# Transformer block: retention, stick-breaking attention and a gated feed-forward layer

A Trainium2 kernel in Tile, and a series of changes to it. Each change is traced through the code, then its result is given.

The kernel normalizes and transposes the tokens, runs gated attention and retention, then a gated feed-forward layer; float32 operands of the products are split into a high and a low part, most of them multiplied by three matmuls, and several large products use seven half-size products in place of eight. The last stage makes two passes over the `NPF` = 11 blocks of `w_ffn_out`: the first accumulates products 0, 2, 3 and 4 in PSUM, the second products 1, 6 and 5 in the order `[6, 7, 8, 9, 10, 5, 4, 3, 2, 1, 0]`. `weights` loads a block, forms its sums on GpSimd and VectorE and splits them on ScalarE and VectorE; `gate_sums` forms the sums of the activations on GpSimd and `gate_split` splits them. Blocks 6 to 10 are kept in SBUF between the passes, and their first-pass sums go to `x` tiles of pool `g0p`, which has two slots shared with `gh0`, `gl0`, `gh1` and `gl1`. Tracked reads and writes, tile slots and the calls of `keep_in_program_order` set the order.

## The inputs

The reference program's inputs, by name, type and shape:

~~~text
x: float32 [1, 512, 1024]
meta_tokens: float32 [16, 1024]
w_in: float32 [1, 1024, 11264]
w_ret_out: float32 [1, 2048, 1024]
w_sb_out: float32 [1, 1024, 1024]
w_out: float32 [1, 1024, 1024]
w_ffn_in: float32 [1, 1024, 5632]
w_ffn_out: float32 [1, 2816, 1024]
norm_mix_pre: float32 [1, 1024]
norm_mix_post: float32 [1, 1024]
norm_ffn_pre: float32 [1, 1024]
norm_ffn_post: float32 [1, 1024]
~~~

## The kernel

This version passes the check below. Parts that the changes do not touch are left out, as marked.

~~~python
from contextlib import ExitStack
import numpy as np
import concourse.bass as bass
import concourse.tile as tile
from concourse import mybir
from concourse.masks import make_identity
from concourse._compat import with_exitstack
F32 = mybir.dt.float32
F32R = mybir.dt.float32r
AF = mybir.ActivationFunctionType
ALU = mybir.AluOpType
PSUM = bass.MemoryType.PSUM
P = 128
NM = 16
T = 512
L = NM + T
NT = T // P
D = 1024
KD = D // P
RH, DK, DV = 4, 256, 512
SH, DH = 16, 64
FF = 2816
NF = FF // P
O_RQ, O_RK, O_RV, O_RG = 0, 1024, 2048, 4096
O_SQ, O_SK, O_SV, O_GA, O_GB = 6144, 7168, 8192, 9216, 10240
LS = "left"
RS = "right"
# ... lines 28 to 46 left out
):
# ... lines 48 to 51 left out
    ps_p = ctx.enter_context(tc.tile_pool(name="ps_p", bufs=2, space=PSUM))
    ps_b = ctx.enter_context(tc.tile_pool(name="ps_b", bufs=2, space=PSUM))
    ps_ac = ctx.enter_context(ExitStack())
    ps_a = ps_ac.enter_context(tc.tile_pool(name="ps_a", bufs=2, space=PSUM))
    def bank_p():
        return ps_p.tile([P, 512], F32, tag="p", name="pp")
    def bank_a():
        return ps_a.tile([P, 2, 512], F32, tag="a", name="pa")
    def bank_b():
        return ps_b.tile([P, 512], F32, tag="b", name="pb")
    cst = ctx.enter_context(tc.tile_pool(name="cst", bufs=1, side=LS, reuse_waits="tile"))
    wraw = ctx.enter_context(tc.tile_pool(name="wraw", bufs=2, side=LS, reuse_waits="tile"))
    wun = ctx.enter_context(tc.tile_pool(name="wun", bufs=5, side=LS, reuse_waits="tile"))
    ident = cst.tile([P, P], F32, name="ident")
    make_identity(nc, ident)
    nhalf = cst.tile([P, 1], F32, name="nhalf")
    nc.vector.memset(nhalf, -0.5)
    pinned = [False]
    def keep(ins):
        return tc.keep_in_program_order(ins) if pinned[0] else ins
    def mm(*args, **kw):
        return keep(nc.tensor.matmul(*args, **kw))
    def turned(dst, src, idn):
        return keep(nc.tensor.transpose(dst, src, idn))
    def lo_of(lo, src, hi):
        nc.vector.tensor_tensor(lo, src, hi.bitcast(F32), op=ALU.subtract)
    def split(hi, lo, src):
        nc.scalar.activation(hi, src, AF.Copy)
        lo_of(lo, src, hi)
    def load_units(src, kn, cn, views, wun=wun):
        raw = wraw.tile([P, kn, cn], F32, tag="raw", name="raw")
        nc.sync.dma_start(raw, src.rearrange("(k p) c -> p k c", p=P))
        res = []
        for ks, kl, cs, cl in views:
            wh = wun.tile([P, kl, cl], F32R, tag="wh", name="wh")
            wl = wun.tile([P, kl, cl], F32R, tag="wl", name="wl")
            split(wh, wl, raw[:, ks : ks + kl, cs : cs + cl])
            res.append((wh, wl))
        return res
    def feat_units(src, kn=KD):
        cn = src.shape[1]
        return load_units(src, kn, cn, [(0, kn, c, P) for c in range(0, cn, P)])
    def feat_mm(dst, unit, xh, xl, kn=KD):
        wh, wl = unit
        for k in range(kn):
            mm(dst, wh[:, k, :], xh(k), start=(k == 0), stop=False)
            mm(dst, wh[:, k, :], xl(k), start=False, stop=False)
            mm(dst, wl[:, k, :], xh(k), start=False, stop=(k == kn - 1))
    def tok_mm(dst, units, xh, xl, first=True, last=True, k0=0):
        n = sum(u[0].shape[1] for u in units)
        i = 0
        for wh, wl in units:
            for kk in range(wh.shape[1]):
                k = k0 + i
                mm(dst, xh(k), wh[:, kk, :], start=(first and i == 0), stop=False)
                mm(dst, xh(k), wl[:, kk, :], start=False, stop=False)
                i += 1
                mm(dst, xl(k), wh[:, kk, :], start=False, stop=(last and i == n))
    def rstd_of(dst, ss, eps, scale, n=P):
        nc.vector.tensor_scalar(dst, ss, scale, eps, op0=ALU.mult, op1=ALU.add)
        nc.gpsimd.tensor_tensor(dst, dst, nhalf[:n], op=ALU.pow)
    H, KH = T // 2, KD // 2
    class Tokens:
        def __init__(self, xT, xL, off):
            self.xT, self.xL, self.off, self.sums = xT, xL, off, {}
        def quarter(self, i, j):
            k, t = slice(KH * i, KH * (i + 1)), slice(self.off + H * j, self.off + H * (j + 1))
            return self.xT[:, k, t], self.xL[:, k, t]
        def combine(self, pool, temps):
            f32 = lambda b: (b[0].bitcast(F32), b[1].bitcast(F32))
            b11, b12, b21, b22 = [f32(self.quarter(i, j)) for i in range(2) for j in range(2)]
            t1, t2, t3, t4, u1, u3 = temps
            def differ(eng, dst, p, q, tmp):
                eng.tensor_tensor(dst, p[0], q[0], op=ALU.subtract)
                eng.tensor_tensor(tmp, p[1], q[1], op=ALU.subtract)
                eng.tensor_tensor(dst, dst, tmp, op=ALU.add)
            def less(eng, dst, p, t):
                eng.tensor_tensor(dst, p[0], t, op=ALU.subtract)
                eng.tensor_tensor(dst, dst, p[1], op=ALU.add)
# ... lines 131 to 134 left out
            for n, t in ((2, t2), (3, t3), (1, t1), (4, t4)):
                th = pool.tile([P, KH, H], F32R, name=f"th{n}", bufs=1)
                tl = pool.tile([P, KH, H], F32R, name=f"tl{n}", bufs=1)
                split(th, tl, t)
                self.sums[n] = (th, tl)
        def operand(self, name):
            h, l = self.quarter(int(name[1]) - 1, int(name[2]) - 1) if name[0] == "b" else self.sums[int(name[1])]
            return (lambda k: h[:, k, :]), (lambda k: l[:, k, :])
    PRODUCTS = [("a11", "b11"), ("a12", "b21"), ("s2", "t2"), ("s3", "t3"), ("s1", "t1"), ("s4", "b22"), ("a22", "t4")]
    def wun_split(v):
        wh = wun.tile([P, v.shape[1], v.shape[2]], F32R, tag="wh", name="wh")
        wl = wun.tile([P, v.shape[1], v.shape[2]], F32R, tag="wl", name="wl")
        split(wh, wl, v)
        return wh, wl
    def feat_quarters(src, sums):
        raw = wraw.tile([P, KD, 2 * P], F32, tag="raw", name="raw")
# ... lines 151 to 153 left out
        x = sums.tile([P, KD, P], F32, tag="st", name="st")
        y = sums.tile([P, KD, P], F32, tag="st", name="st")
# ... lines 156 to 164 left out
    def tok_quarters(src, sums):
        raws = []
        for i in range(2):
            raw = wraw.tile([P, KH, 512], F32, tag="raw", name="raw")
# ... lines 169 to 172 left out
        x = sums.tile([P, KH, 256], F32, tag="st", name="st")
        y = sums.tile([P, KH, 256], F32, tag="st", name="st")
# ... lines 175 to 203 left out
    def feat_seven(u, tok, ub):
        def product(n, dst):
            a, b = PRODUCTS[n]
            feat_mm(dst, u[a], *tok.operand(b), KH)
        one = iter([bank_p, bank_p, lambda: bank_a()[:, 0, :]])
        seven(product, lambda: next(one)()[:, :H], lambda: bank_b().rearrange("p (a b) -> p a b", a=2), ub)
    def tok_seven(u, tok, ub):
        def product(n, dst):
            a, b = PRODUCTS[n]
            xh, xl = tok.operand(b)
            wh, wl = u[a]
            for s in range(2):
                ts_ = slice(s * P, (s + 1) * P)
                tok_mm(dst[:, s * 256 : (s + 1) * 256], [(wh, wl)], lambda k: xh(k)[:, ts_], lambda k: xl(k)[:, ts_])
        one = iter([bank_p, bank_p, bank_b])
        seven(product, lambda: next(one)(), bank_a, ub)
    hpool = ctx.enter_context(ExitStack())
    hn = hpool.enter_context(tc.tile_pool(name="hn", bufs=1, side=LS, reuse_waits="tile"))
    hT = hn.tile([P, KD, L], F32R, name="hT")
    hL = hn.tile([P, KD, L], F32R, name="hL")
    xm = hn.tile([P, KD, 48], F32R, name="xm")
    def xtok(k):
        return hT[:, k, NM:]
    def ltok(k):
        return hL[:, k, NM:]
    def meta_mm(dst, units):
        i = 0
        n = sum(u[0].shape[1] for u in units)
        for wh, wl in units:
            for kk in range(wh.shape[1]):
                mm(dst, xm[:, i, :], wh[:, kk, :], start=(i == 0), stop=False)
                i += 1
                mm(dst, xm[:, i - 1, :], wl[:, kk, :], start=False, stop=(i == n))
    mspc = ExitStack()
    msp = mspc.enter_context(tc.tile_pool(name="msp", bufs=1, side=RS, reuse_waits="tile"))
    mS = msp.tile([P, KD, T], F32, name="mS")
    NGE = 3
    gae = msp.tile([P, NGE, T], F32, name="gae")
    s2y = ExitStack()
    ypool = s2y.enter_context(tc.tile_pool(name="ypool", bufs=1, side=RS, reuse_waits="tile"))
    ysb = ypool.tile([P, KD, T], F32, name="ysb")
    class Work:
        def __init__(self):
            self.items, self.cur, self.units = [], None, {}
        def add(self, load, steps):
            self.items.append((load, steps))
        def step(self):
            while True:
                if self.cur is None:
# ... lines 253 to 257 left out
                    self.cur = steps(self.units.pop(id(load)))
                    if self.items and id(self.items[0][0]) not in self.units:
                        self.units[id(self.items[0][0])] = self.items[0][0]()
                try:
# ... lines 262 to 264 left out
        def drain(self):
            while self.step():
                pass
# ... lines 268 to 279 left out
    def feat_steps(dst, unit, xh, xl, kn=KD):
        wh, wl = unit
        for k in range(kn):
            mm(dst, wh[:, k, :], xh(k), start=(k == 0), stop=False)
            mm(dst, wh[:, k, :], xl(k), start=False, stop=False)
            mm(dst, wl[:, k, :], xh(k), start=False, stop=(k == kn - 1))
            yield 3 * xh(k).shape[-1]
# ... lines 287 to 296 left out
    with tc.tile_pool(name="s2", bufs=2, side=RS, reuse_waits="tile") as s2:
        mask = s2.tile([P, L], F32, name="mask", bufs=1)
        nc.gpsimd.memset(mask, 0.0)
        nc.gpsimd.affine_select(mask[:, T - P + NM :], mask[:, T - P + NM :], [[-1, P]], ALU.is_gt, 1.0, base=0, channel_multiplier=1)
        NS = 3
        sms = []
        ams = []
        vms = []
        for i in range(NS):
            t = s2.tile([P, L + 2], F32, name=f"sm{i}", bufs=1)
            nc.gpsimd.memset(t[:, L : L + 2], 1.0)
            sms.append(t)
        for i in range(2):
            am = s2.tile([48, T], F32R, name=f"am{i}", bufs=1)
            nc.gpsimd.memset(am.bitcast(F32), 0.0)
            ams.append(am)
            vm = s2.tile([48, 4, P], F32R, name=f"vm{i}", bufs=1)
            nc.gpsimd.memset(vm.bitcast(F32), 0.0)
            vms.append(vm)
        vts = {}
        class Values:
            def __init__(self, c):
                self.c = c
            def load(self):
                c = self.c
                src = w_in[:, O_SV + 256 * c : O_SV + 256 * (c + 1)]
                self.vt = vts[c] = s2.tile([P, NT, 4, P], F32R, tag="vt", name="vt")
                self.units = load_units(src, KD, 256, [(0, 4, 0, 256), (4, 4, 0, 256)])
            def part(self, js):
                vt = self.vt
                for j in js:
                    ps = bank_p()[:, :256]
                    t0 = NM + j * P
                    yield from tok_steps(ps, self.units, lambda k: hT[:, k, t0 : t0 + P], lambda k: hL[:, k, t0 : t0 + P])
                    pv = ps.rearrange("p (h d) -> p h d", h=4)
                    split(vt[:, j, :, 0:DH], vt[:, j, :, DH:], pv)
            def tail(self, bank=bank_p):
# ... lines 334 to 341 left out
                vs = s2.tile([NM, 256], F32, tag="vs", name="vs", bufs=1)
                nc.scalar.activation(vs, ps[32:48], AF.Copy)
                nc.vector.tensor_tensor(vs, ps[0:16], vs, op=ALU.add)
                vv = vs.rearrange("p (h d) -> p h d", h=4)
                vm = vms[self.c % 2]
                split(vm[0:16, :, 0:DH], vm[0:16, :, DH:], vv)
                nc.scalar.activation(vm[32:48, :, :], vm[0:16, :, :].bitcast(F32), AF.Copy)
            def first(self):
                return (self.load, lambda _: self.part((0, 1)))
            def second(self):
                def steps(_):
                    yield from self.part((2, 3))
                    yield from self.tail()
                return (lambda: None, steps)
        qks = {}
        flat = lambda t: t.rearrange("p a b -> p (a b)")
        def qk_work(work, p):
            def q_load():
                return feat_units(w_in[:, O_SQ + P * p : O_SQ + P * (p + 1)])
            def q_steps(us):
                ps = bank_p()
                yield from feat_steps(ps, us[0], xtok, ltok)
                qa = s2.tile([P, T], F32R, tag="qa", name="qa")
                qb = s2.tile([P, T], F32R, tag="qb", name="qb")
# ... lines 366 to 370 left out
            def k_load():
                return feat_units(w_in[:, O_SK + P * p : O_SK + P * (p + 1)])
            def k_steps(us):
                ka = s2.tile([P, 2, 264], F32R, tag="ka", name="ka")
                kb = s2.tile([P, 2, 264], F32R, tag="kb", name="kb")
                kl = s2.tile([P, 2, 264], F32R, tag="kl", name="kl")
# ... lines 377 to 389 left out
        def gate_work(work, off, f, dst):
            def load():
                return feat_units(w_in[:, off + P * f : off + P * (f + 1)])
            def steps(us):
                ps = bank_p()
                yield from feat_steps(ps, us[0], xtok, ltok)
                nc.scalar.activation(dst, ps, AF.Sigmoid)
            work.add(load, steps)
        cnt = [0]
        def score(p, hd, i):
            qs, kd, kl = qks[p]
            q, kk = qs[hd], kd[hd]
            hs = slice(0, 64) if hd == 0 else slice(64, 128)
            n = NM + (i + 1) * P
            r0 = L - n
            ts_ = slice(i * P, (i + 1) * P)
            z = bank_a()
            if n > 512:
# ... lines 408 to 412 left out
                o3 = lambda t: t.rearrange("p (a b) -> p a b", a=2)
            else:
                zv = z[:, 0, :n]
                mm(zv, q[:, ts_], kk[:, :n], start=True, stop=False)
# ... lines 417 to 421 left out
            sp = s2.tile([P, n], F32, tag=f"sp{i}", name="sp", bufs=2)
            nc.scalar.activation(o3(sp), zv, AF.Sigmoid, scale=0.125)
            rev = sm[:, r0:L][:, ::-1]
            nc.vector.tensor_tensor_scan(rev, rev, mask[:, r0:][:, ::-1], 1.0, op0=ALU.mult, op1=ALU.max)
            nc.gpsimd.affine_select(sp[:, n - P : n], sp[:, n - P : n], [[-1, P]], ALU.is_gt, 0.0, base=0, channel_multiplier=1)
            nc.vector.tensor_tensor(sp, sp, sm[:, r0 + 1 : L + 1], op=ALU.mult)
            return sp
        def turn_meta(hd, att):
            am = ams[hd]
            pt = bank_b()
            for i in range(NT):
                turned(pt[:NM, i * P : (i + 1) * P], att[i][:, 0:NM], ident)
            nc.scalar.activation(am[0:16, :], pt[:NM, :], AF.Copy)
            lo_of(am[32:48, :], pt[:NM, :], am[0:16, :])
        def turn(j, att):
            w = T - j * P
            pt = bank_b()
            for i in range(j, NT):
                turned(pt[:, (i - j) * P : (i - j + 1) * P], att[i][:, NM + j * P : NM + (j + 1) * P], ident)
            ah = s2.tile([P, w], F32R, tag=f"ah{j}", name="ah", bufs=1 + (j > 1))
            al = s2.tile([P, w], F32R, tag=f"al{j}", name="al", bufs=1 + (j > 1))
            split(ah, al, pt[:, :w])
            return ah, al
        def values(p, hd, aT):
            hl = (2 * p + hd) % 4
            vt, vm, am = vts[p // 2], vms[(p // 2) % 2], ams[hd]
            y = bank_b()
            mm(y, vm[:, hl, :], am, start=True, stop=False)
            for n, j in enumerate((3, 2, 1, 0)):
                for t in range(2):
                    mm(y[:, j * P :], vt[:, j, hl, :], aT[j][t], start=False, stop=(n == NT - 1 and t == 1))
            a, b = (slice(0, 64), slice(64, 128)) if hd == 0 else (slice(64, 128), slice(0, 64))
            nc.scalar.activation(ysb[a, p, :], y[b], AF.Copy)
            nc.vector.tensor_tensor(ysb[a, p, :], y[a], ysb[a, p, :], op=ALU.add)
        def pair(p):
            att = ({}, {})
            aT = ({}, {})
            def z(hd, i):
                att[hd][i] = score(p, hd, i)
            def t(hd, j):
                aT[hd][j] = turn(j, att[hd])
            def tm(hd, j):
                turn_meta(hd, att[hd])
            def pv(hd, j):
                values(p, hd, aT[hd])
            def nop(hd, j):
                pass
# ... lines 469 to 473 left out
            ]
            head = [(3.0, nop, 0, 0)] if p == 0 else []
            return [(w, lambda fn=fn, hd=hd, i=i: fn(hd, i)) for w, fn, hd, i in head + seq]
        NPAIR = SH // 2
        grow = s2.tile([KD, P], F32, name="grow", bufs=1)
        gcol = s2.tile([P, KD], F32, name="gcol", bufs=1)
# ... lines 480 to 482 left out
        def xload(i):
            if i == NT:
                nc.sync.dma_start(xts[i][:NM], meta)
            else:
                nc.sync.dma_start(xts[i], x[i * P : (i + 1) * P, :])
        def innorm(i):
            n = NM if i == NT else P
            c0 = 0 if i == NT else NM + i * P
            xt = xts[i]
            junk = mS[:, 2 * (i % 3) : 2 * (i % 3) + 2, :].rearrange("p a b -> p (a b)")
            ss = cst.tile([P, 1], F32, name=f"ss{i}")
            nc.scalar.activation(junk[:n], xt[:n], AF.Square, accum_out=ss[:n])
            rstd_of(ss[:n], ss[:n], 1e-6, 1.0 / D, n)
            for j in range(2):
                hx = s2.tile([P, 512], F32, tag=("qa", "qb")[j], name="hx")
                cs = slice(512 * j, 512 * (j + 1))
                nc.vector.scalar_tensor_tensor(hx[:n], xt[:n, cs], ss[:n], gps[:n, j, :], op0=ALU.mult, op1=ALU.mult)
                pt = bank_b().rearrange("p (a b) -> p a b", a=4)
                for a in range(4):
# ... lines 502 to 534 left out
        half = None
        pinned[0] = True
        for p in range(NPAIR):
            work = Work()
# ... lines 539 to 552 left out
            if p == NPAIR - 1:
                for f in range(NGE):
                    gate_work(work, O_GA, f, gae[:, f, :])
                    cols += KD * 3 * T if f + 1 < NGE else 0
            merge(pair(p), work, cols)
            work.drain()
    pinned[0] = False
    tpc = ExitStack()
    tpool = tpc.enter_context(tc.tile_pool(name="tpool", bufs=1, side=LS, reuse_waits="tile"))
    spill = ctx.enter_context(tc.tile_pool(name="spill", bufs=1, space=bass.MemoryType.DRAM))
    mS_d = spill.tile([P, KD, T], F32, name="mS_d")
    ga_d = spill.tile([P, NGE, T], F32, name="ga_d")
    nc.sync.dma_start(ga_d, gae)
    tokens = Tokens(hT, hL, NM)
    with tc.tile_pool(name="s3", bufs=1, side=RS, reuse_waits="tile") as s3:
        yh = s3.tile([P, KD, T], F32R, name="yh")
        yl = s3.tile([P, KD, T], F32R, name="yl")
        for k in range(KD):
            split(yh[:, k, :], yl[:, k, :], ysb[:, k, :])
        tokens.combine(tpool, [s3.tile([P, KH, H], F32, name=f"tt{i}") for i in range(6)])
        for f2 in range(4):
            us = feat_units(w_sb_out[:, 256 * f2 : 256 * (f2 + 1)])
            for e, u in enumerate(us):
                f = 2 * f2 + e
                ps = bank_p()
                feat_mm(ps, u, lambda k: yh[:, k, :], lambda k: yl[:, k, :])
                nc.vector.tensor_tensor(mS[:, f, :], ps, mS[:, f, :], op=ALU.mult)
                if e == 1:
                    nc.sync.dma_start(mS_d[:, f - 1 : f + 1, :], mS[:, f - 1 : f + 1, :])
# ... lines 582 to 584 left out
    RT = 3
    s4 = s4c.enter_context(tc.tile_pool(name="s4", bufs=2, side=RS, reuse_waits="tile"))
    cosT = s4.tile([P, L], F32, name="cosT", bufs=1)
    sinT = s4.tile([P, L], F32, name="sinT", bufs=1)
    nc.scalar.dma_start(cosT, rot[0])
    nc.scalar.dma_start(sinT, rot[1])
    xm2 = s4.tile([P, KH, 48], F32R, name="xm2", bufs=1)
    nc.vector.memset(xm2[:, :, 16:32].bitcast(F32), 0.0)
    xd = s4.tile([P, L], F32, tag="rt", name="xd", bufs=RT)[:, : 2 * KH * NM].rearrange("p (a b c) -> p a b c", a=2, b=KH)
    for i, t in enumerate((hT, hL)):
        nc.vector.tensor_tensor(xd[:, i], t[:, KH:KD, 0:NM].bitcast(F32), t[:, 0:KH, 0:NM].bitcast(F32), op=ALU.subtract)
    nc.vector.tensor_tensor(xd[:, 0], xd[:, 0], xd[:, 1], op=ALU.add)
    split(xm2[:, :, 0:16], xm2[:, :, 32:48], xd[:, 0])
    acc = s4.tile([P, KD, T], F32, name="acc", bufs=1)
    rvm = s4.tile([80, DV], F32R, name="rvm", bufs=1)
    nc.vector.memset(rvm.bitcast(F32), 0.0)
    smt = s4.tile([80, T], F32R, name="smt", bufs=1)
    nc.vector.memset(smt.bitcast(F32), 0.0)
    def tok_units(src, wun=wun):
        us = []
        kt = src.shape[0] // P
        for k in range(0, kt, 4):
            kn = min(4, kt - k)
            us += load_units(src[k * P : (k + kn) * P, :], kn, 512, [(q, 2, 0, 512) for q in range(0, kn, 2)], wun)
        return us
    def rv_proj(h):
        u = tok_quarters(w_in[:, O_RV + DV * h : O_RV + DV * (h + 1)], s4)
        ub = s4.tile([P, 4, 512], F32, tag="ub", name="ub", bufs=1)
        tok_seven(u, tokens, ub)
        ps = bank_b()[:48]
        for c, ws in ((0, ((xm[:, 0:KH], u["a11"]), (xm[:, KH:KD], u["a12"]))), (1, ((xm[:, 0:KH], u["s1"]), (xm2, u["a22"])))):
            cs = slice(256 * c, 256 * (c + 1))
            for i, (m, w) in enumerate(ws):
                for k in range(KH):
                    for j in range(2):
                        mm(ps[:, cs], m[:, k, :], w[j][:, k, :], start=(i + j + k == 0), stop=(i == 1 and j == 1 and k == KH - 1))
        vh = s4.tile([P, NT, DV], F32R, tag="vh", name="vh", bufs=1)
        vl = s4.tile([P, NT, DV], F32R, tag="vl", name="vl", bufs=1)
# ... lines 623 to 626 left out
        vs = s4.tile([P, L], F32, tag="rt", name="vs", bufs=RT)[:NM, :DV]
# ... lines 628 to 632 left out
    def rotate(x1, x2, c, s, shp, hl):
        def tmp():
            t = s4.tile([P, L], F32, tag="rt", name="rt", bufs=RT)
            return shp(t)
        t1, t2 = tmp(), tmp()
        nc.vector.tensor_tensor(t1, x1, c, op=ALU.mult)
        nc.vector.tensor_tensor(t2, x2, s, op=ALU.mult)
        nc.vector.tensor_tensor(t1, t1, t2, op=ALU.subtract)
        split(*hl[0], t1)
        t3, t4 = tmp(), tmp()
        nc.vector.tensor_tensor(t3, x1, s, op=ALU.mult)
        nc.vector.tensor_tensor(t4, x2, c, op=ALU.mult)
        nc.vector.tensor_tensor(t3, t3, t4, op=ALU.add)
        split(*hl[1], t3)
    def qk_tile():
        return s4.tile([P, L], F32R, tag="qk", name="qk", bufs=8)
    def ret_qk(h):
        uq = feat_quarters(w_in[:, O_RQ + DK * h : O_RQ + DK * (h + 1)], s4)
        pq = s4.tile([P, 4, H], F32, tag="ub", name="pq", bufs=1)
# ... lines 652 to 668 left out
    def ret_scores(h, q, k):
        st = []
        dec = s4.tile([P, L], F32, tag="dec", name="dec", bufs=1)
# ... lines 672 to 678 left out
        tm = s4.tile([P, T], F32, tag="rt", name="tm", bufs=RT)
        nc.vector.tensor_tensor(tm[:NM], pb[:NM], dec[0:NM, NM:], op=ALU.mult)
        split(smt[0:16, :], smt[32:48, :], tm[:NM])
        nc.scalar.activation(smt[64:80, :], smt[0:16, :].bitcast(F32), AF.Copy)
        for j in range(NT):
# ... lines 684 to 690 left out
            tm = s4.tile([P, T], F32, tag="rt", name="tm", bufs=RT)
            nc.vector.tensor_tensor(tm[:, :w], pb[:, :w], dec[:, :w], op=ALU.mult)
            sh = s4.tile([P, w], F32R, tag=f"sh{j}", name="sh", bufs=1)
            sl = s4.tile([P, w], F32R, tag=f"sl{j}", name="sl", bufs=1)
# ... lines 695 to 697 left out
    def ret_pv(h, st, vts, us, gts):
        for i in range(NT):
# ... lines 700 to 708 left out
            stt = s4.tile([P, 6], F32, tag="bn", name="bn")
            nc.vector.bn_stats(stt, y)
            mv = s4.tile([P, 2], F32, tag="mv", name="mv")
            nc.vector.bn_aggr(mv, stt)
            rs = s4.tile([P, 1], F32, tag="rs", name="rs")
            rstd_of(rs, mv[:, 1:2], 1e-5, 1.0)
            yn = s4.tile([P, DV], F32, tag="rt", name="yn", bufs=RT)
            nc.vector.tensor_scalar(yn, y, mv[:, 0:1], rs, op0=ALU.subtract, op1=ALU.mult)
            nc.vector.tensor_tensor(gts[i], yn, gts[i], op=ALU.mult)
    def ret_gate(u):
        ub = s4.tile([P, 4, 512], F32, tag="ub", name="ub", bufs=1)
        tok_seven(u, tokens, ub)
        g = s4.tile([P, NT, DV], F32, tag="g", name="g", bufs=1)
        for q in range(4):
            c, t = q // 2, q % 2
            dst = g[:, 2 * t : 2 * t + 2, 256 * c : 256 * (c + 1)]
            nc.scalar.activation(dst, ub[:, q, :].rearrange("p (a b) -> p a b", a=2), AF.Silu)
        return [g[:, i, :] for i in range(NT)]
# ... lines 727 to 746 left out
    def first(f, ps):
        nc.scalar.activation(acc[:, f, :], ps, AF.Copy)
    def add(f, ps):
        nc.vector.tensor_tensor(acc[:, f, :], ps, acc[:, f, :], op=ALU.add)
    vts = rv_proj(0)
    for h in range(RH):
# ... lines 753 to 758 left out
        if h + 1 < RH:
            vts = rv_proj(h + 1)
            ret_out(h, yT, first if h == 0 else add)
        else:
            gall = [s4.tile([P, 4, T], F32, tag=t, name="ga", bufs=1) for t in ("vh", "vl")]
            ga = [gall[f // 4][:, f % 4, :] for f in range(KD)]
            base = []
            for f in range(0, KD, 2):
                mb = s4.tile([P, 2, T], F32, tag="st", name="mb")
                nc.sync.dma_start(mb, mS_d[:, f : f + 2, :])
                base += [mb[:, 0, :], mb[:, 1, :]]
                def gate(f):
                    nc.vector.tensor_tensor(acc[:, f, :], acc[:, f, :], ga[f], op=ALU.mult)
                    nc.vector.tensor_tensor(acc[:, f, :], acc[:, f, :], base[f], op=ALU.add)
                for e in range(f, f + 2):
                    if e < NGE:
                        nc.sync.dma_start(ga[e], ga_d[:, e, :])
                    else:
                        (u,) = feat_units(w_in[:, O_GA + P * e : O_GA + P * (e + 1)])
                        ps = bank_p()
# ... lines 779 to 781 left out
            def merge(f, ps):
                t = s4.tile([P, L], F32, tag="rt", name="mg", bufs=RT)[:, :T]
                nc.vector.tensor_tensor(t, ps, ga[f], op=ALU.mult)
                nc.vector.tensor_tensor(t, t, acc[:, f, :], op=ALU.add)
                split(hT[:, f, NM:], hL[:, f, NM:], t)
# ... lines 787 to 789 left out
    s6 = ctx.enter_context(tc.tile_pool(name="s6", bufs=1, side=RS, reuse_waits="tile"))
    h2 = s6.tile([P, NT, D], F32, name="h2")
    s6c = ExitStack()
    sst = s6c.enter_context(tc.tile_pool(name="sst", bufs=2, side=RS, reuse_waits="tile"))
    n2 = s6c.enter_context(tc.tile_pool(name="n2", bufs=1, side=RS, reuse_waits="tile"))
    nT = n2.tile([P, KD, T], F32R, name="nT")
    nL = n2.tile([P, KD, T], F32R, name="nL")
    with tc.tile_pool(name="s6w", bufs=4, side=RS, reuse_waits="tile") as s6w, tc.tile_pool(
        name="s6t", bufs=2, side=RS, reuse_waits="tile"
    ) as s6t:
        gpost = s6t.tile([P, D], F32, name="gpost", bufs=1)
        gffn = s6t.tile([P, D], F32, name="gffn", bufs=1)
# ... lines 802 to 806 left out
        def col(name):
            return s6t.tile([P, 1], F32, tag=name, name=name, bufs=4)
        st = {}
        def out_half(i, c):
            t0 = NM + i * P
            if c == 0:
                st[i] = (s6t.tile([P, D], F32, tag="mix", name="mix", bufs=3), [col("sc0"), col("sc1")])
            mix, sc = st[i]
            cs = slice(512 * c, 512 * (c + 1))
            ps = bank_b() if i < 2 and c == 0 else bank_p()
            tok_mm(ps, us[c], lambda k: hT[:, k, t0 : t0 + P], lambda k: hL[:, k, t0 : t0 + P])
            sq = s6t.tile([P, 512], F32, tag="sq", name="sq")
            nc.scalar.activation(sq, ps, AF.Square, accum_out=sc[c])
            nc.vector.tensor_tensor(mix[:, cs], ps, gpost[:, cs], op=ALU.mult)
        def norms(i):
            mix, sc = st[i]
# ... lines 823 to 826 left out
            for c in range(2):
                cs = slice(512 * c, 512 * (c + 1))
                nc.vector.scalar_tensor_tensor(h2[:, i, cs], mix[:, cs], rs, h2[:, i, cs], op0=ALU.mult, op1=ALU.add)
                sq = s6t.tile([P, 512], F32, tag="sq", name="sq")
                nc.scalar.activation(sq, h2[:, i, cs], AF.Square, accum_out=sq2[c])
# ... lines 832 to 834 left out
            for c in range(2):
                cs = slice(512 * c, 512 * (c + 1))
                nc.vector.scalar_tensor_tensor(mix[:, cs], h2[:, i, cs], r2, gffn[:, cs], op0=ALU.mult, op1=ALU.mult)
        def turn2(i):
            mix, _ = st[i]
            for j in range(2):
                pt = bank_b().rearrange("p (a b) -> p a b", a=4)
                for a in range(4):
                    c = (4 * j + a) * P
                    turned(pt[:, a, :], mix[:, c : c + P], ident)
                ks = slice(4 * j, 4 * j + 4)
                split(nT[:, ks, i * P : (i + 1) * P], nL[:, ks, i * P : (i + 1) * P], pt)
        def ffn_units(f2):
            return [feat_units(w_ffn_in[:, o + 256 * f2 : o + 256 * (f2 + 1)]) for o in (0, FF)]
# ... lines 849 to 857 left out
        def begin(f, b, cs):
            feat_mm(early[f][:, b, cs], ffn0[b][f], lambda k: nT[:, k, cs], lambda k: nL[:, k, cs])
        begin(0, 0, slice(0, 3 * P)), begin(0, 1, slice(0, 3 * P))
        for f, b in begun:
            begin(f, b, slice(3 * P, T))
    hpool.close()
    gp = ctx.enter_context(tc.tile_pool(name="gp", bufs=1, side=LS, reuse_waits="tile"))
    NPF, NTA = NF // 2, 3
    gt = gp.tile([P, NPF, 4, H], F32, name="gt")
    tqa = gp.tile([P, NTA, 3, H], F32, name="tqa")
    tqs = {k: tqa[:, k] for k in range(NTA)}
    def gate_sums(k, eng=nc.gpsimd):
        b11, b12, b21, b22 = [gt[:, k, i, :] for i in range(4)]
        t2, t3, t4 = [tqs[k][:, i, :] for i in range(3)]
        sub = lambda d, p, q: keep2(eng.tensor_tensor(d, p, q, op=ALU.subtract))
        sub(t3, b22, b12)
        sub(b12, b12, b11)
        sub(t2, b22, b12)
        sub(t4, b21, t2)
    def keep2(ins):
        return tc.keep_in_program_order(ins)
    ntok = Tokens(nT, nL, 0)
    with tc.tile_pool(name="s7", bufs=2, side=RS, reuse_waits="tile") as s7:
        for f2 in range(NF // 2):
            if f2 == 0:
                ua, ub_ = ffn0
                for e in range(2):
                    f = 2 * f2 + e
                    ps = early[f] if f < 1 else bank_a()
                    for b, u in ((0, ua[e]), (1, ub_[e])):
                        if (f, b) not in begun:
                            feat_mm(ps[:, b, :], u, lambda k: nT[:, k, :], lambda k: nL[:, k, :])
                    s = s7.tile([P, T], F32, tag="ub", name="s")
                    nc.scalar.activation(s, ps[:, 0, :], AF.Silu)
                    nc.vector.tensor_tensor(gt[:, f2, 2 * e : 2 * e + 2, :], *[v.rearrange("p (t n) -> p t n", t=2) for v in (ps[:, 1, :], s)], op=ALU.mult)
                ntok.combine(s7, [gt[:, r] for r in range(NPF - 6, NPF)])
                continue
            ua, ub_ = [feat_quarters(w_ffn_in[:, o + 256 * f2 : o + 256 * (f2 + 1)], sst) for o in (0, FF)]
            qa, qb = [s7.tile([P, 4, H], F32, tag="ub", name="ub") for _ in range(2)]
            feat_seven(ua, ntok, qa)
            nc.scalar.activation(qa, qa, AF.Silu)
            feat_seven(ub_, ntok, qb)
            nc.vector.tensor_tensor(gt[:, f2], qb, qa, op=ALU.mult)
            if f2 - 1 < NTA:
                gate_sums(f2 - 1)
    s6c.close()
    g0p = ctx.enter_context(tc.tile_pool(name="g0p", bufs=2, side=RS, reuse_waits="tile"))
    g0 = [g0p.tile([P, 4, H], F32R, tag="x", name=n) for n in ("gh0", "gl0")]
    ps_ac.close()
    ps_c = ctx.enter_context(tc.tile_pool(name="ps_c", bufs=4, space=PSUM))
    def bank_c():
        return ps_c.tile([P, 512], F32, tag="c", name="pc")
    KEPT = NPF - 5
    POOLS = (0,1,2,8,9,10)
    SLOTS = ("wgwsswgwssw", "gwsswg")
    with tc.tile_pool(name="s8", bufs=2, side=RS, reuse_waits="tile") as s8:
        gfin = s8.tile([P, D], F32, name="gfin", bufs=1)
        nc.scalar.dma_start(gfin, g_ffn_post.to_broadcast([P, D]))
        fo = s8.tile([P, NT, D], F32, name="fo", bufs=1)
        tqb = s8.tile([P, NPF - NTA, 3, H], F32, name="tqb", bufs=1)
        for k in range(NTA, NPF):
            tqs[k] = tqb[:, k - NTA]
        def col(name):
            return s8.tile([P, 1], F32, tag=name, name=name, bufs=NT)
        part = [[] for _ in range(NT)]
        def square(i, cs):
            sc = col(f"s{len(part[i])}")
            part[i].append(sc)
            sq = s8.tile([P, 512], F32, tag="sq", name="sq")
            nc.scalar.activation(sq[:, : cs.stop - cs.start], fo[:, i, cs], AF.Square, accum_out=sc)
        def gained(i, cs, eng=nc.gpsimd):
            ins = eng.tensor_tensor(fo[:, i, cs], fo[:, i, cs], gfin[:, cs], op=ALU.mult)
            if pinned[0]:
                keep2(ins)
        def rms(i):
            ss, rs = part[i][0], col("rs")
            for o in part[i][1:]:
                nc.vector.tensor_tensor(ss, ss, o, op=ALU.add)
            nc.vector.tensor_scalar(rs, ss, 1.0 / D, 1e-6, op0=ALU.mult, op1=ALU.add)
            keep2(nc.gpsimd.tensor_tensor(rs, rs, nhalf, op=ALU.pow))
            return rs
        def fin(i, rs):
            for c in range(2):
                cs = slice(512 * c, 512 * (c + 1))
                nc.vector.scalar_tensor_tensor(fo[:, i, cs], fo[:, i, cs], rs, h2[:, i, cs], op0=ALU.mult, op1=ALU.add)
                nc.sync.dma_start(out[i * P : (i + 1) * P, cs], fo[:, i, cs])
        raws, gs, ws = {}, {}, {}
        def gate_split(k, b):
            if b == 1 and k == orders[1][-1]:
                g0[:] = [g0p.tile([P, 4, H], F32R, tag="x", name=n) for n in ("gh1", "gl1")]
            parts = (((gt[:, k, 0:2], (0, 4)), (tqs[k][:, 0:2], (2, 3))), ((gt[:, k, 2:4], (1, 5)), (tqs[k][:, 2:3], (6,))))
            for i, (src, ms) in enumerate(parts[b]):
                n = len(ms)
                pool = (s8, gp)[(b * NPF + orders[b].index(k)) % 2]
                if k == orders[0][0] and b == 0 or k == orders[1][-1] and b == 1:
                    gh, gl = [g[:, 2 * i : 2 * i + 2] for g in g0]
                else:
                    gh = pool.tile([P, 2, H], F32R, tag="gh", name="gh", bufs=2)
                    gl = pool.tile([P, 2, H], F32R, tag="gl", name="gl", bufs=2)
                split(gh[:, :n], gl[:, :n], src)
                for j, m in enumerate(ms):
                    gs[k, m] = gh[:, j, :], gl[:, j, :]
        def weights(k, b):
            kept = k >= KEPT
            if b == 0 or not kept:
                slot = SLOTS[b][k]
                if slot == "w":
                    raw = wraw.tile([P, 4, 512], F32, tag="raw", name="raw")
                elif slot == "g":
                    raw = gp.tile([P, 4, 512], F32, tag="rawg", name="rawg")
                else:
                    raw = s8.tile([P, 4, 512], F32, tag="raws", name="raws", bufs=2)
                src = w_ffn_out[2 * k * P : 2 * (k + 1) * P, :].rearrange("(k p) c -> p k c", p=P)
                nc.sync.dma_start(raw.rearrange("p (k a) c -> p k (a c)", k=2), src)
                raws[k] = raw
            raw = raws[k]
            a11, a21, a12, a22 = [raw[:, i, :] for i in range(4)]
            at = lambda u, i: (u[0][:, i, :], u[1][:, i, :])
            tt = lambda d, p, q, op: keep2(nc.gpsimd.tensor_tensor(d, p, q, op=op))
            vv = lambda d, p, q, op: nc.vector.tensor_tensor(d, p, q, op=op)
            if b == 0:
                x = g0p.tile([P, 2, 512], F32, tag="x", name="x") if kept else raw[:, 2:4, :]
                s1, s2 = x[:, 0, :], x[:, 1, :]
                tt(s1, a21, a22, ALU.add)
                vv(a21, a11, a21, ALU.subtract)
                (tt if k in POOLS else vv)(s2, a22, a21, ALU.subtract)
                u, v = wun_split(raw[:, 0:2, :]), wun_split(x)
                ws.setdefault(k, {}).update({0: at(u, 0), 3: at(u, 1), 4: at(v, 0), 2: at(v, 1)})
            else:
                u = wun_split(raw[:, 2:4, :])
                if not kept:
                    vv(a21, a11, a21, ALU.subtract)
                tt(a21, a22, a21, ALU.subtract)
                tt(a11, a12, a21, ALU.subtract)
                v = wun_split(raw[:, 0:1, :])
                ws[k].update({1: at(u, 0), 6: at(u, 1), 5: at(v, 0)})
        def product(n, k, start, stop, ss=(0, 1)):
            (xh, xl), (wh, wl) = gs[k, n], ws[k][n]
            for s in ss:
                ts_ = slice(s * P, (s + 1) * P)
                for dst, cs in ps[n][s]:
                    mm(dst, xh[:, ts_], wh[:, cs], start=start, stop=False)
                    mm(dst, xh[:, ts_], wl[:, cs], start=False, stop=False)
                    mm(dst, xl[:, ts_], wh[:, cs], start=False, stop=stop)
        full = slice(0, 512)
        AHEAD = 2
        orders = [list(range(NPF)), list(range(KEPT, NPF)) + list(range(KEPT))[::-1]]
        for b in range(2):
            order = orders[b]
            prods = ((0, 2, 3, 4), (1, 6, 5))[b]
            ps = {n: [[(f(), full)] for _ in range(2)] for n, f in zip(prods, (bank_p, bank_b, bank_c, bank_c))}
# ... lines 1009 to 1011 left out
            TAIL = 1 if b == 0 else 2
            for n, k in enumerate(order):
                if b == 0 or n >= AHEAD:
                    weights(k, b)
                    gate_split(k, b)
                if b == 0 and NTA <= k + 2 < NPF:
                    gate_sums(k + 2)
                if b == 1 and n >= NPF - 3:
                    product(1, k, False, n == NPF - 1)
                    product(6, k, False, n == NPF - 1)
                elif n < NPF - TAIL:
                    for m in prods:
                        product(m, k, n == 0, False)
            rest = order[NPF - TAIL :]
            pinned[0] = b == 1
            def finish(n, ss=(0, 1)):
                for k in rest:
                    product(n, k, False, k == rest[-1], ss)
            one = lambda n, s: ps[n][s][0][0]
            q = lambda c, t, s: fo[:, 2 * t + s, 512 * c : 512 * (c + 1)]
            plus = lambda d, p, o: nc.vector.tensor_tensor(d, p, o, op=ALU.add)
            c0, c1 = slice(0, 512), slice(512, 1024)
            if b == 0:
                finish(0)
                for k in orders[1][:AHEAD]:
                    weights(k, 1)
                gate_split(orders[1][0], 1)
                for s in range(2):
                    nc.scalar.activation(q(0, 0, s), one(0, s), AF.Copy)
                for n, dst, src in ((2, (0, 1), (0, 0)), (3, (1, 0), (0, 1)), (4, (1, 1), (1, 0)), (4, (0, 1), (0, 1))):
                    if dst != src:
                        finish(n)
                    if dst == (1, 1):
                        gate_split(orders[1][1], 1)
                    for s in range(2):
                        plus(q(*dst, s), one(n, s), q(*src, s))
                        if dst == (1, 1):
                            square(2 + s, c1)
                            gained(2 + s, c1)
            else:
                product(5, order[-3], False, False)
                for n, c, cs in ((1, 0, c0), (6, 1, c1)):
# ... lines 1054 to 1066 left out
                for s in range(2):
                    for d, cs in ps[5][s]:
                        plus(fo[:, 2 + s, cs], d, fo[:, 2 + s, cs])
                        square(2 + s, cs)
                        gained(2 + s, cs, nc.vector)
                for s in range(2):
                    fin(2 + s, rms(2 + s))
_INS = [
# ... lines 1075 to 1077 left out
_OUTS = [((1, T, D), "float32")]
def _tables():
    half = DK // 2
    inv = 10000.0 ** (-np.arange(half, dtype=np.float64) / half)
    inv = inv.astype(np.float32)
    ang = (inv[:, None] * np.arange(L, dtype=np.float32)[None, :]).astype(np.float32).astype(np.float64)
    rot = np.stack([np.cos(ang), np.sin(ang)]).astype(np.float32)
    lg = np.log1p(-(2.0 ** (-5.0 - np.arange(RH, dtype=np.float64))))
    diff = np.arange(L)[None, :] - np.arange(P)[:, None]
    dec = np.where(diff >= 0, np.exp(lg[:, None, None] * np.maximum(diff, 0)[None]), 0.0) * DK**-0.5
    return rot, dec.astype(np.float32)
def kernel(**inputs):
# ... lines 1090 to 1097 left out
    for name, a in given:
        arrays[f"in_{name}_dram"] = a
        args.append(nc.dram_tensor(f"in_{name}_dram", a.shape, _mybir.dt.from_np(a.dtype), kind="ExternalInput").ap())
    for i, (shape, dtype) in enumerate(_OUTS):
        dt = _mybir.dt.from_np(np.dtype(dtype))
        args.append(nc.dram_tensor(f"out_{i}_dram", shape, dt, kind="ExternalOutput").ap())
# ... lines 1104 to 1108 left out
~~~

## The check

Each version is built for the chip and then run in the instruction-level simulator with its race detector on. The run must end, and the outputs must be finite and agree with the reference within bounds. A version can fail by a data race (a PSUM bank conflict among them), a semaphore race, a deadlock, NaN or inf, wrong values, a read of memory that it has not written, or a refusal by the build. The simulator fills memory that was never written with NaN and refuses most reads of bytes that still belong to an earlier tile. Tile gives a tile its slot at its first write; tiles of one tag take their slots in the order in which the code first writes them, while other ready work may be reordered; a deadlock over slots is found when the kernel is built.

## Change 1, to the kernel above

~~~diff
--- before.py
+++ after.py
@@ -908,7 +908,7 @@
     def bank_c():
         return ps_c.tile([P, 512], F32, tag="c", name="pc")
     KEPT = NPF - 5
-    POOLS = (0,1,2,8,9,10)
+    POOLS = (0,1,2)
     SLOTS = ("wgwsswgwssw", "gwsswg")
     with tc.tile_pool(name="s8", bufs=2, side=RS, reuse_waits="tile") as s8:
         gfin = s8.tile([P, D], F32, name="gfin", bufs=1)
@@ -957,6 +957,10 @@
                 split(gh[:, :n], gl[:, :n], src)
                 for j, m in enumerate(ms):
                     gs[k, m] = gh[:, j, :], gl[:, j, :]
+        def last_sums(k):
+            a11, s3, a12, a22 = [raws[k][:, i, :] for i in range(4)]
+            keep2(nc.gpsimd.tensor_tensor(s3, a22, s3, op=ALU.subtract))
+            keep2(nc.gpsimd.tensor_tensor(a11, a12, s3, op=ALU.subtract))
         def weights(k, b):
             kept = k >= KEPT
             if b == 0 or not kept:
@@ -1016,6 +1020,8 @@
                     gate_split(k, b)
                 if b == 0 and NTA <= k + 2 < NPF:
                     gate_sums(k + 2)
+                if b == 0 and k > KEPT:
+                    last_sums(k - 1)
                 if b == 1 and n >= NPF - 3:
                     product(1, k, False, n == NPF - 1)
                     product(6, k, False, n == NPF - 1)
@@ -1033,6 +1039,7 @@
             c0, c1 = slice(0, 512), slice(512, 1024)
             if b == 0:
                 finish(0)
+                last_sums(NPF - 1)
                 for k in orders[1][:AHEAD]:
                     weights(k, 1)
                 gate_split(orders[1][0], 1)
~~~

The change drops 8, 9 and 10 from `POOLS` and adds `last_sums`, which rewrites two quarters of a kept `raws[k]` on GpSimd during the first pass. Two things are to be checked: whether each kept `raws[k]` has its `a21` and `a11` differences applied exactly once before the second pass splits them, and whether `last_sums` writes only after the first pass's `wun_split` has read `raw[:, 0:2, :]`.

The loop calls `last_sums(k - 1)` when `k > KEPT`, so for blocks 6 to 9, and `last_sums(NPF - 1)` adds block 10: once for each of the five kept blocks. `weights(k, 1)` is unchanged. For a kept block it skips the load and the `vv` line and still runs `tt(a21, a22, a21, ALU.subtract)` and `tt(a11, a12, a21, ALU.subtract)`.

Let d be the difference that the first pass leaves in `a21`. `last_sums` turns it into `a22 - d`; the second pass turns that into `a22 - (a22 - d)`, which is d again. `a11` then becomes `a12 - d`, where `a12 - (a22 - d)` is wanted. The differences are applied twice.

At the second place, `last_sums(k - 1)` is written after `weights(k - 1, 0)`, so its writes wait for both reads by `wun_split(raw[:, 0:2, :])`. That order holds. The fault stays arithmetic: `wun_split(raw[:, 0:1, :])` puts the wrong `a11` into `ws[k][5]`, and product 5 adds five wrong blocks of eleven into `fo[:, 2 + s, cs]`.

Verdict: it gives wrong values.

Result: the version gave wrong values.

~~~text
output 0 (1, 512, 1024): relative error 4.374e-01 (under 2e-2 is asked for); farthest at (0, 349, 21): -5.122466087341309 for 20.582656860351562
~~~

## Change 2, to the kernel above

~~~diff
--- before.py
+++ after.py
@@ -908,7 +908,7 @@
     def bank_c():
         return ps_c.tile([P, 512], F32, tag="c", name="pc")
     KEPT = NPF - 5
-    POOLS = (0,1,2,8,9,10)
+    POOLS = range(11)
     SLOTS = ("wgwsswgwssw", "gwsswg")
     with tc.tile_pool(name="s8", bufs=2, side=RS, reuse_waits="tile") as s8:
         gfin = s8.tile([P, D], F32, name="gfin", bufs=1)
@@ -926,9 +926,7 @@
             sq = s8.tile([P, 512], F32, tag="sq", name="sq")
             nc.scalar.activation(sq[:, : cs.stop - cs.start], fo[:, i, cs], AF.Square, accum_out=sc)
         def gained(i, cs, eng=nc.gpsimd):
-            ins = eng.tensor_tensor(fo[:, i, cs], fo[:, i, cs], gfin[:, cs], op=ALU.mult)
-            if pinned[0]:
-                keep2(ins)
+            keep2(eng.tensor_tensor(fo[:, i, cs], fo[:, i, cs], gfin[:, cs], op=ALU.mult))
         def rms(i):
             ss, rs = part[i][0], col("rs")
             for o in part[i][1:]:
~~~

The change computes every first-pass `s2` on GpSimd and makes `gained` keep its instruction in program order at every call. Two things are to be checked: whether the fixed GpSimd order, now including the first-pass `gained` calls, leaves no cycle with waits for slots, and whether each `s2` reads `a21` after VectorE's subtraction and before `wun_split` reads `x`.

`keep2` fixes this order on GpSimd: per first-pass block `s1`, `s2` and, for blocks 1 to 8, `gate_sums(k + 2)`; then the subtractions of `weights` for blocks 6 and 7 of the second pass; then two `gained` calls; then block 8 onward. `gained` works in place on `fo` and takes no slot. It waits for `plus` and `square`, hence for `finish(4)`, whose operands come from first-pass GpSimd work ahead of it. `s2` takes no slot either, since `s1` writes each kept `x` first. `x` of blocks 6 and 7 waits for block 0's products, and `x` of block k from 8 on waits for the splits of block k - 2. All of these depend on instructions earlier in the fixed order, so no cycle forms.

`vv(a21, a11, a21, ALU.subtract)` overwrites what `s1` reads, so it waits for `s1`; `s2` reads its result, so it waits for `vv`. `wun_split(x)` is written after both halves are filled, and its ScalarE copy and VectorE subtraction wait for `s1` and `s2`. The chain runs one way and every value is complete when read.

Verdict: it passes the check.

Result: the version passed the check.

## Change 3, on top of change 2

~~~diff
--- before.py
+++ after.py
@@ -862,7 +862,7 @@
             begin(f, b, slice(3 * P, T))
     hpool.close()
     gp = ctx.enter_context(tc.tile_pool(name="gp", bufs=1, side=LS, reuse_waits="tile"))
-    NPF, NTA = NF // 2, 3
+    NPF, NTA = NF // 2, 2
     gt = gp.tile([P, NPF, 4, H], F32, name="gt")
     tqa = gp.tile([P, NTA, 3, H], F32, name="tqa")
     tqs = {k: tqa[:, k] for k in range(NTA)}
@@ -908,7 +908,7 @@
     def bank_c():
         return ps_c.tile([P, 512], F32, tag="c", name="pc")
     KEPT = NPF - 5
-    POOLS = range(11)
+    POOLS = (0,1,2)
     SLOTS = ("wgwsswgwssw", "gwsswg")
     with tc.tile_pool(name="s8", bufs=2, side=RS, reuse_waits="tile") as s8:
         gfin = s8.tile([P, D], F32, name="gfin", bufs=1)
@@ -978,7 +978,7 @@
                 s1, s2 = x[:, 0, :], x[:, 1, :]
                 tt(s1, a21, a22, ALU.add)
                 vv(a21, a11, a21, ALU.subtract)
-                (tt if k in POOLS else vv)(s2, a22, a21, ALU.subtract)
+                (tt if k < NTA else vv)(s2, a22, a21, ALU.subtract)
                 u, v = wun_split(raw[:, 0:2, :]), wun_split(x)
                 ws.setdefault(k, {}).update({0: at(u, 0), 3: at(u, 1), 4: at(v, 0), 2: at(v, 1)})
             else:
~~~

The change lowers `NTA` from 3 to 2, which moves one block from `tqa` to `tqb`, and selects the engine for `s2` by `k < NTA`. Two things are to be checked: whether `gate_sums` fills `tqs[k]` exactly once for every `k` before `gate_split` reads it, and whether VectorE's `s2` overwrites `a22` only after GpSimd's `s1` has read it.

With `NTA` = 2, the test `f2 - 1 < NTA` calls `gate_sums` for blocks 0 and 1, which live in `tqa`. In the first pass `NTA <= k + 2 < NPF` holds for k from 0 to 8 and calls it for blocks 2 to 10, which live in the nine blocks of `tqb`. That is eleven calls, one per block, so the in-place `sub(b12, b12, b11)` runs once each. `gate_sums(2)` is written in iteration 0 and `gate_split(2, 0)` in iteration 2, so the split waits for the sums. `tqa` loses 3 KiB per partition and `tqb` gains 3 KiB, so the total while both are live is unchanged.

`s2` is now VectorE's for blocks 2 to 10. In blocks 2 to 5, `s2` is `a22` itself. GpSimd's `s1` reads `a21` and `a22`; `vv` overwrites `a21` and so waits for `s1`, and `s2` reads the new `a21` and so follows `vv`. `a22` is therefore overwritten only after its read. In blocks 6 to 10 `s2` goes to a separate `x`, whose slot `s1` has already taken. GpSimd's fixed order loses the `s2` of blocks 2 to 10 and takes `gate_sums(2)` later, behind block 0's sums; `gate_sums(2)` needs nothing that is written after it.

Verdict: it passes the check.

Result: the version passed the check.

## Change 4, on top of change 3

~~~diff
--- before.py
+++ after.py
@@ -908,7 +908,6 @@
     def bank_c():
         return ps_c.tile([P, 512], F32, tag="c", name="pc")
     KEPT = NPF - 5
-    POOLS = (0,1,2)
     SLOTS = ("wgwsswgwssw", "gwsswg")
     with tc.tile_pool(name="s8", bufs=2, side=RS, reuse_waits="tile") as s8:
         gfin = s8.tile([P, D], F32, name="gfin", bufs=1)
@@ -941,13 +940,11 @@
                 nc.sync.dma_start(out[i * P : (i + 1) * P, cs], fo[:, i, cs])
         raws, gs, ws = {}, {}, {}
         def gate_split(k, b):
-            if b == 1 and k == orders[1][-1]:
-                g0[:] = [g0p.tile([P, 4, H], F32R, tag="x", name=n) for n in ("gh1", "gl1")]
             parts = (((gt[:, k, 0:2], (0, 4)), (tqs[k][:, 0:2], (2, 3))), ((gt[:, k, 2:4], (1, 5)), (tqs[k][:, 2:3], (6,))))
             for i, (src, ms) in enumerate(parts[b]):
                 n = len(ms)
                 pool = (s8, gp)[(b * NPF + orders[b].index(k)) % 2]
-                if k == orders[0][0] and b == 0 or k == orders[1][-1] and b == 1:
+                if k == 0 and b == 0:
                     gh, gl = [g[:, 2 * i : 2 * i + 2] for g in g0]
                 else:
                     gh = pool.tile([P, 2, H], F32R, tag="gh", name="gh", bufs=2)
~~~

The change removes the unused `POOLS` and the tiles `gh1` and `gl1`, so the second pass's last `gate_split` takes its tiles from `s8` or `gp`. Two things are to be checked: whether the `gh` and `gl` slots it needs can be freed although `product(5, order[-3], False, False)` is written later, and whether `g0` is released before the kept `x` tiles need its slots.

`gate_split(0, 1)` has index 10 in `orders[1]`, and (11 + 10) % 2 selects `gp`, where it asks for two `gh` with `bufs=2`. Block 2, index 8, used `gp` before it: its first `gh` carries products 1 and 5, its second product 6. From `n >= NPF - 3` the loop issues only products 1 and 6. Product 6 of block 2 frees the second `gh`; the first stays for `product(5, order[-3], False, False)`, with `order[-3]` = 2. Block 0's first `gh` takes the free slot and stays for its own product 5. Its second `gh` finds 2 of 2 slots held.

The product that would free one is written with `pinned[0]` true, so `keep` leaves it behind the loop's product 6 of block 0. That product reads the very `gh` that waits. The circle is closed.

At the other place, `k == 0 and b == 0` is the only writer of `g0`; `gh0` and `gl0` are released after block 0's first-pass products, and blocks 6 and 7 take their slots. The build stops over `gh`.

Verdict: it deadlocks.

Result: the version deadlocked.

~~~text
DeadlockException: Deadlock detected!
Tile gh_12281 (needed by I-12283, InstActivation from kernel.py::79) is waiting for a slot of tag 'gh' (without tag= or offset=, a tile's tag is its name) of pool 'gp' (bufs=2); all of that tag's slots are held by gh_12211, gh_12277.
If the tiles on a line above must be live at the same time, raise bufs= for their tag or give some of them another tag.
  line 1099, in kernel: with _tile.TileContext(nc, schedule_with_timeline_sim=True) as tc:
~~~

## Change 5, to the kernel above

~~~diff
--- before.py
+++ after.py
@@ -908,7 +908,7 @@
     def bank_c():
         return ps_c.tile([P, 512], F32, tag="c", name="pc")
     KEPT = NPF - 5
-    POOLS = (0,1,2,8,9,10)
+    POOLS = (0,1,2)
     SLOTS = ("wgwsswgwssw", "gwsswg")
     with tc.tile_pool(name="s8", bufs=2, side=RS, reuse_waits="tile") as s8:
         gfin = s8.tile([P, D], F32, name="gfin", bufs=1)
~~~

The change drops 8, 9 and 10 from `POOLS`, so `s2` for those blocks is computed on VectorE instead of GpSimd. Two things are to be checked: whether VectorE's `s2` and GpSimd's `s1` fill both halves of `x` before `wun_split` reads it, and whether the `g0p` slots for tag `x` still pass between tiles without a cycle of waits.

For blocks 8, 9 and 10, `tt(s1, a21, a22, ALU.add)` on GpSimd writes `x[:, 0, :]`, and `vv` now writes `s2` to `x[:, 1, :]`. `vv(a21, a11, a21, ALU.subtract)` waits until `s1` has read the old `a21`, and `s2` needs the new one, so `s2` follows `s1`. `wun_split(x)` is written after both and reads all of `x` on ScalarE and VectorE; each reader waits for GpSimd's half and VectorE's half. Both are full when read.

Tag `x` has two slots, first written in the order `gh0`, `gl0`, `x` of blocks 6 to 10, `gh1`, `gl1`. `x` of block 8 needs the slot of block 6, released by block 6's splits; block 10 needs block 8's, whose `s2` is now on VectorE. That `s2` waits only for `s1` and `vv` of block 8, both written before block 9's sums, so nothing it needs stands behind the waiting `s1` of block 10. `gh1` and `gl1` follow blocks 9 and 10, whose splits belong to the first pass. The slots pass forward without a cycle.

Verdict: it passes the check.

Result: the version passed the check.

## Change 6, on top of change 2

~~~diff
--- before.py
+++ after.py
@@ -908,7 +908,6 @@
     def bank_c():
         return ps_c.tile([P, 512], F32, tag="c", name="pc")
     KEPT = NPF - 5
-    POOLS = range(11)
     SLOTS = ("wgwsswgwssw", "gwsswg")
     with tc.tile_pool(name="s8", bufs=2, side=RS, reuse_waits="tile") as s8:
         gfin = s8.tile([P, D], F32, name="gfin", bufs=1)
@@ -947,7 +946,7 @@
             for i, (src, ms) in enumerate(parts[b]):
                 n = len(ms)
                 pool = (s8, gp)[(b * NPF + orders[b].index(k)) % 2]
-                if k == orders[0][0] and b == 0 or k == orders[1][-1] and b == 1:
+                if k == 0 and b == 0:
                     gh, gl = [g[:, 2 * i : 2 * i + 2] for g in g0]
                 else:
                     gh = pool.tile([P, 2, H], F32R, tag="gh", name="gh", bufs=2)
@@ -978,7 +977,7 @@
                 s1, s2 = x[:, 0, :], x[:, 1, :]
                 tt(s1, a21, a22, ALU.add)
                 vv(a21, a11, a21, ALU.subtract)
-                (tt if k in POOLS else vv)(s2, a22, a21, ALU.subtract)
+                (tt if k < NTA else vv)(s2, a22, a21, ALU.subtract)
                 u, v = wun_split(raw[:, 0:2, :]), wun_split(x)
                 ws.setdefault(k, {}).update({0: at(u, 0), 3: at(u, 1), 4: at(v, 0), 2: at(v, 1)})
             else:
~~~

The change selects the engine for `s2` by `k < NTA` and limits the use of `g0` in `gate_split` to the first block of the first pass. Two things are to be checked: whether `gh1` and `gl1`, still requested but no longer written, leave slot handling sound, and whether the last `gate_split` can get `gp` slots while `product(5, order[-3], False, False)` is still to read an earlier tile.

At `k == orders[1][-1]` the line `g0[:] = [...]` still requests `gh1` and `gl1`, but `k == 0 and b == 0` is false there and nothing writes them. A tile gets its slot at its first write, so they hold none of the two `x` slots. `gh0` and `gl0` are freed after block 0's first-pass products. For `k >= NTA`, VectorE's `s2` follows `vv`, which follows `s1`. This place holds.

The last `gate_split` is block 0's, index 10, and lands in `gp`, as did block 2's at index 8. Each needs two `gh`, and the tag has two slots. In the last three rounds the loop runs products 1 and 6 only. So block 2's product-6 tile is freed, and its first tile remains for `product(5, order[-3], False, False)`. Block 0's first `gh` fills the freed slot and must itself wait for a product 5 after the loop; its second `gh` has none.

That deferred product 5 is written while `pinned[0]` is true, so it keeps its place behind product 6 of block 0. Product 6 needs the second `gh`, the second `gh` needs block 2's slot, and that slot needs the deferred product: a deadlock.

Verdict: it deadlocks.

Result: the version deadlocked.

~~~text
DeadlockException: Deadlock detected!
Tile gh_12283 (needed by I-12285, InstActivation from kernel.py::79) is waiting for a slot of tag 'gh' (without tag= or offset=, a tile's tag is its name) of pool 'gp' (bufs=2); all of that tag's slots are held by gh_12211, gh_12279.
If the tiles on a line above must be live at the same time, raise bufs= for their tag or give some of them another tag.
  line 1101, in kernel: with _tile.TileContext(nc, schedule_with_timeline_sim=True) as tc:
~~~

## Change 7, on top of change 3

~~~diff
--- before.py
+++ after.py
@@ -908,7 +908,6 @@
     def bank_c():
         return ps_c.tile([P, 512], F32, tag="c", name="pc")
     KEPT = NPF - 5
-    POOLS = (0,1,2)
     SLOTS = ("wgwsswgwssw", "gwsswg")
     with tc.tile_pool(name="s8", bufs=2, side=RS, reuse_waits="tile") as s8:
         gfin = s8.tile([P, D], F32, name="gfin", bufs=1)
@@ -941,8 +940,6 @@
                 nc.sync.dma_start(out[i * P : (i + 1) * P, cs], fo[:, i, cs])
         raws, gs, ws = {}, {}, {}
         def gate_split(k, b):
-            if b == 1 and k == orders[1][-1]:
-                g0[:] = [g0p.tile([P, 4, H], F32R, tag="x", name=n) for n in ("gh1", "gl1")]
             parts = (((gt[:, k, 0:2], (0, 4)), (tqs[k][:, 0:2], (2, 3))), ((gt[:, k, 2:4], (1, 5)), (tqs[k][:, 2:3], (6,))))
             for i, (src, ms) in enumerate(parts[b]):
                 n = len(ms)
~~~

The change removes the unused `POOLS` and the request for `gh1` and `gl1`, while the second pass's last `gate_split` still writes through `g0`. Two things are to be checked: whether the tiles `gh0` and `gl0` still own their bytes when that `gate_split` writes them, and whether the kept `x` tiles can get their `g0p` slots in the first pass without a cycle of waits.

`gate_split(0, 1)` still takes the branch `k == orders[1][-1] and b == 1`, and `g0` still names `gh0` and `gl0`. A tile is released only after all its accessors, which now include these splits and block 0's second-pass products. The tiles therefore own their bytes at that write, but they hold 2 of 2 slots of tag `x` until the second pass ends.

In the first pass, block 6 is the first kept block. Its `tt(s1, a21, a22, ALU.add)` is the first write of its `x` and waits for one of those slots. `vv` may not overwrite `a21` before `s1` reads it, so the sums of block 6 stop, and with them `weights(6, 1)`, which needs the new `a21`. Block 6's raw tile, the single `rawg` slot by `SLOTS[0][6]`, is thus never released. In the second pass `SLOTS[1]` gives `rawg` to block 5 and then block 0. Block 0 cannot load, `ws[0][1]` is never made, and product 1 of block 0, a reader of `gh0` and `gl0`, cannot issue. The `x` slots wait on themselves.

Verdict: it deadlocks.

Result: the version deadlocked.

~~~text
DeadlockException: Deadlock detected!
Tile rawg_12072 (needed by I-12073, InstDMACopy from kernel.py::966) is waiting for a slot of tag 'rawg' (without tag= or offset=, a tile's tag is its name) of pool 'gp' (bufs=1); all of that tag's slots are held by rawg_11610.
Tile raws_12156 (needed by I-12157, InstDMACopy from kernel.py::966) is waiting for a slot of tag 'raws' (without tag= or offset=, a tile's tag is its name) of pool 's8' (bufs=2); all of that tag's slots are held by raws_11710, raws_11760.
Tile x_11612 (needed by I-11613, InstTensorTensor from kernel.py::971) is waiting for a slot of tag 'x' (without tag= or offset=, a tile's tag is its name) of pool 'g0p' (bufs=2); all of that tag's slots are held by gh0_11299, gl0_11300.
[cut]
~~~
